# A change to a kernel

A Trainium2 kernel in Tile. Each change is traced through the code before it is run; then its result is given, and at the end why.

## The inputs

From the reference program:

~~~python
D_MODEL = 1024
BATCH = 1
SEQ = 2048
DEPTH = 2
DEC_BATCH = 1
DEC_SEQ = 64
PAST_LEN = 256
CHUNK = 64
HEAD_DIM = 64
N_HEADS_A = 16
N_KV_A = 2
WINDOW_A = 128
PAST_CHUNKS_A = WINDOW_A // CHUNK
N_HEADS_B = 16
PAST_CHUNKS_B = 8
REL_CLIP_B = 128
T5_BUCKETS = 32
T5_MAX_DIST = 128
WIDTH_A = N_HEADS_A * HEAD_DIM
WIDTH_B = N_HEADS_B * HEAD_DIM
IN_A = 2 * WIDTH_A + 2 * N_KV_A * HEAD_DIM
IN_B = 2 * WIDTH_B + 2 * N_HEADS_B * HEAD_DIM
EPS = 1e-6
NEG_INF = -1e30
kernel_name = 'hybrid_streaming_swa_sink_chunkband_step'
_drawn_inputs = setup_inputs
def setup_inputs(seed: int = 0) -> dict:
    key = jax.random.key(seed)
    ks = jax.random.split(key, 20)
    f32 = jnp.float32
    la = min(WINDOW_A, PAST_LEN)
    lb = min(PAST_CHUNKS_B * CHUNK, PAST_LEN)
    nrm = lambda k, shape, s=1.0: (jax.random.normal(k, shape, f32) * s).astype(f32)
    return {
        'x_prompt': nrm(ks[0], (BATCH, SEQ, D_MODEL)),
        'x_sample': nrm(ks[1], (DEC_BATCH, DEC_SEQ, D_MODEL)),
        'cache_k_a': nrm(ks[2], (DEC_BATCH, la, N_KV_A, HEAD_DIM)),
        'cache_v_a': nrm(ks[3], (DEC_BATCH, la, N_KV_A, HEAD_DIM)),
        'cache_k_b': nrm(ks[4], (DEC_BATCH, lb, N_HEADS_B, HEAD_DIM)),
        'cache_v_b': nrm(ks[5], (DEC_BATCH, lb, N_HEADS_B, HEAD_DIM)),
        't5_table': nrm(ks[6], (T5_BUCKETS, N_HEADS_A), 0.3),
        'norm_a': 1.0 + nrm(ks[7], (D_MODEL,), 0.02),
        'w_in_a': nrm(ks[8], (D_MODEL, IN_A), D_MODEL ** -0.5),
        'q_norm_a': 1.0 + nrm(ks[9], (HEAD_DIM,), 0.02),
        'k_norm_a': 1.0 + nrm(ks[10], (HEAD_DIM,), 0.02),
        'sinks_a': nrm(ks[11], (N_HEADS_A,), 0.5),
        'w_out_a': nrm(ks[12], (WIDTH_A, D_MODEL), WIDTH_A ** -0.5),
        'norm_b': 1.0 + nrm(ks[13], (D_MODEL,), 0.02),
        'w_in_b': nrm(ks[14], (D_MODEL, IN_B), D_MODEL ** -0.5),
        'q_norm_b': 1.0 + nrm(ks[15], (HEAD_DIM,), 0.02),
        'k_norm_b': 1.0 + nrm(ks[16], (HEAD_DIM,), 0.02),
        'rel_bias_b': nrm(ks[17], (N_HEADS_B, 2 * REL_CLIP_B + 1), 0.3),
        'w_out_b': nrm(ks[18], (WIDTH_B, D_MODEL), WIDTH_B ** -0.5),
    }
def setup_inputs(seed=0):
    import zlib
    import numpy as np
    out = dict(_drawn_inputs(seed))
    spreads = {}
    factors = {'t5_table': 2.804,
     'norm_a': 2.834,
     'q_norm_a': 8.0,
     'sinks_a': 64.0,
     'norm_b': 2.726,
     'q_norm_b': 8.0,
     'rel_bias_b': 4.377}
    for name, (base, spread) in spreads.items():
        noise = np.random.default_rng([zlib.crc32(name.encode()), seed]).standard_normal(out[name].shape)
        drawn = base * np.exp(spread * noise) if base else spread * noise
        out[name] = __import__('jax').numpy.asarray(drawn.astype(out[name].dtype))
    for name, factor in factors.items():
        out[name] = (out[name] * factor).astype(out[name].dtype)
    return out
~~~

## The kernel

This version passes the check below. Parts that the changes do not touch are left out, as marked.

~~~python
import math
from contextlib import ExitStack
import concourse.bass as bass
import concourse.tile as tile
from concourse import mybir
from concourse.masks import make_identity
from concourse._compat import with_exitstack
F32 = mybir.dt.float32
F32R = mybir.dt.float32r
F16 = mybir.dt.float16
I32 = mybir.dt.int32
AF = mybir.ActivationFunctionType
ALU = mybir.AluOpType
AX = mybir.AxisListType
P = 128
D = 1024
KC = 8
SEQ = 2048
TS = 64
TOK = SEQ + TS
UT = 256
NU = SEQ // UT
NT = SEQ // P
NO = 8
OT = TOK // NO
HD = 64
CA = 128
CB = 256
EPS = 1e-6
BIG = 1e30
VL = 383
WB = 3
XB = 4
XN = 7
MORE = 4.7
WN = 12
AVG_A = 5.02
AL, AP_ = 0.7, 4
BL, BP_ = 1.8, 4
FR = 0.6
KEEP = [1, 1] + [0] * (NU - 1)
PACE_B = 2.45
PACE_S = 2.9
QY = 1
NS = 4
HB, WB_, PB, VB = 2.0 ** 10, 2.0 ** 14, 2.0 ** 14, 16.0
LAG = 4
SQB = 4
HALF = 5 * 2 * P
TURNED = (0, 1)
TURNED_A = (1,)
# ... lines 52 to 84 left out
):
    nc = tc.nc
    cp = ctx.enter_context(tc.tile_pool(name="cp", bufs=1))
    sb = ctx.enter_context(tc.tile_pool(name="sb", bufs=2))
    pp = ctx.enter_context(tc.tile_pool(name="pp", bufs=2, space=bass.MemoryType.PSUM))
    dr = ctx.enter_context(tc.tile_pool(name="dr", bufs=1, space=bass.MemoryType.DRAM))
    uid = [0]
    def const(shape, name, dt=F32):
        return cp.tile(shape, dt, tag=name, name=name)
    def t(tag, shape, bufs=2, dt=F32):
        uid[0] += 1
        return sb.tile(shape, dt, tag=tag, name=f"{tag}_{uid[0]}", bufs=bufs)
    def psum(tag, cols, bufs, pool=None):
        uid[0] += 1
        return (pool or pp).tile([P, cols], F32, tag=tag, name=f"{tag}_{uid[0]}", bufs=bufs)
# ... lines 100 to 122 left out
    held = {}
# ... lines 124 to 146 left out
    S_W, C_B, G_B, C_T = (lambda h, i=i: scl[:, h, i : i + 1] for i in range(4))
    S_WO, S_OG, C_O = (scl[:, 8, i : i + 1] for i in range(3))
# ... lines 149 to 151 left out
    def scan_source(i):
        if i < 64:
            return w_in_b[i // 8, i % 8 // 2, :, i % 2, :]
        if i < 80:
            return w_o_b[(i - 64) // 8, i % 8 // 2, :, i % 2, :]
        return cv_b[2 * (i - 80) : 2 * (i - 80) + 2].rearrange("e p c h d -> p e (c h d)")
# ... lines 158 to 171 left out
    def times(dst, a, c):
        nc.vector.tensor_scalar(dst, a, c, 1.0, op0=ALU.mult, op1=ALU.mult)
    def largest(j, a, b):
        assert set(range(a, b)) <= set(scanned)
        nc.vector.tensor_reduce(
            top[:, j : j + 1], most[:, a:b], axis=AX.X, op=ALU.max, apply_absolute_value=True
        )
    def tp_bank():
        run_all("scales")
        return psum("tp", 512, 1)
    def run_all(name):
        while held[name]:
            bg.run(held[name].pop(0))
    def across(a, b):
        ps = tp_bank()
        for j in range(a, b):
            nc.tensor.transpose(ps[0:1, (j - a) * P : (j - a + 1) * P], top[:, j : j + 1], ident)
        nc.vector.tensor_reduce(
            row[:, a:b], ps[0:1, 0 : (b - a) * P].rearrange("p (j q) -> p j q", j=b - a),
            axis=AX.X, op=ALU.max,
        )
        nc.vector.tensor_scalar(row[:, a:b], row[:, a:b], 1e-12, 1.0, op0=ALU.max, op1=ALU.mult)
    def powers(m, e, r):
        nc.vector.tensor_scalar(
            e.bitcast(I32), m.bitcast(I32), 0x7F800000, None, op0=ALU.bitwise_and
        )
        nc.vector.reciprocal(r, e)
    def everywhere(h, o):
        ps = tp_bank()
        w = o.shape[1]
        nc.tensor.matmul(ps[:, 0:w], ones[0:1, 0:1].to_broadcast([1, P]), o, start=True, stop=True)
        def fn():
            nc.vector.tensor_copy(scl[:, h, 0:w], ps[:, 0:w])
            if h < 8:
                nc.vector.tensor_scalar(gsb[:, h], gain[:, 1, :], S_W(h), 1.0, op0=ALU.mult, op1=ALU.mult)
        held["scales"].append(bg.put(0.3, fn, True))
    def value_top(ws):
        for c, (w, _) in enumerate(ws[::2]):
            nc.vector.tensor_reduce(
                most[:, 80 + c : 81 + c], w.h[:, :, P:].bitcast(F32), axis=AX.XY, op=ALU.max,
                apply_absolute_value=True,
            )
        nc.vector.tensor_reduce(
            top[:, 10:11], most[:, 80:84], axis=AX.X, op=ALU.max, apply_absolute_value=True
        )
    def value_across():
        ps = tp_bank()
        nc.tensor.transpose(ps[0:1, 0:P], top[:, 10:11], ident)
        m, e, r, o = row[:, 40:41], row[:, 41:42], row[:, 42:43], row[:, 44:46]
        nc.vector.tensor_reduce(m, ps[0:1, 0:P], axis=AX.X, op=ALU.max)
        nc.vector.tensor_scalar(m, m, 1e-12, 1.0, op0=ALU.max, op1=ALU.mult)
        powers(m, e, r)
        times(o[:, 0:1], r, VB)
        times(o[:, 1:2], e, 0.5 / VB)
    def value_scales():
        ps = tp_bank()
        nc.tensor.matmul(
            ps[:, 0:2], ones[0:1, 0:1].to_broadcast([1, P]), row[:, 44:46], start=True, stop=True
        )
        nc.vector.tensor_copy(sva, ps[:, 0:2])
    def input_top(h):
        mv = most[:, 8 * h : 8 * h + 8]
        nc.vector.tensor_tensor(mv, mv, gain[:, 1, :], op=ALU.mult)
        largest(h, 8 * h, 8 * h + 8)
    def input_across(h):
        across(h, h + 1)
        e, r, o = row[:, 16:17], row[:, 17:18], row[:, 20:24]
        powers(row[:, h : h + 1], e, r)
        times(o[:, 0:1], r, WB_)
        times(o[:, 1:2], e, 1 / (HB * WB_))
        times(o[:, 3:4], e, 0.5 / (HB * WB_))
        nc.vector.scalar_tensor_tensor(
            o[:, 2:3], e, 1 / VB, o[:, 3:4],
            op0=ALU.mult, op1=ALU.mult,
        )
    def input_scales(h):
        everywhere(h, row[:, 20:24])
    def output_top():
        largest(8, 64, 80)
        largest(9, 80, 84)
# ... lines 252 to 267 left out
    def output_scales():
        everywhere(8, row[:, 32:35])
# ... lines 270 to 296 left out
    vec = dr.tile([2, 16, VL], F32, tag="vec", name="vec")
    skew = dr.tile([2, 16, P, VL], F32, tag="skew", name="skew")
    def behind(x, anchor):
        tc.add_manual_dep(
            x, anchor.name,
            mybir.DependencyInfo(mybir.DependencyClass.NoSync, mybir.DependencyReason.DATA),
            reason="order",
        )
    def bias_vectors_a():
        oh = held["oh"]
        ps = tp_bank()
        nc.tensor.matmul(ps[:16, :VL], tab[:32, :16], oh[:32, :VL], start=True, stop=True)
        held["va"] = va = t("row", [P, VL], 2)
        nc.vector.tensor_scalar(va[:16, :VL], ps[:16, :VL], -1.0, 1.0, op0=ALU.mult, op1=ALU.mult)
    def bias_vectors_b():
        held["vb"] = vb = t("res", [P, 2 * OT], 2)
        vr = t("res", [P, 2 * OT], 2)
        load(vr[:16, :257], rel_rev)
        nc.vector.memset(vb[:16, 0:127], 0.0)
        nc.vector.tensor_scalar(
            vb[:16, 127:383], vr[:16, 0:256], vr[:16, 0:1], -1.0, op0=ALU.subtract, op1=ALU.mult
        )
    def keep(layer):
        store(vec[layer], held[("va", "vb")[layer]][:16, :VL])
    held["heads"], held["row"] = [], []
    def spread_step():
        if held["row"]:
            layer, h, row = held["row"].pop()
            behind(store(skew[layer, h], row).ins, held["last"])
        if held["heads"]:
            layer, h = held["heads"].pop(0)
            row = t("row", [P, VL], 2)
            behind(load(row, vec[layer, h].partition_broadcast(P)).ins, held["last"])
            held["row"].append((layer, h, row))
    BT = const([P, 3 * 640], "BT")
    def bias_tile(layer, head):
# ... lines 333 to 342 left out
        nc.gpsimd.memset(near[0:64, 192:256], BIG)
        if layer == 0 or head < 3:
            nc.gpsimd.memset(b[64:128, 0:64], BIG)
        return b
# ... lines 347 to 360 left out
    def copy_caches(i):
        dst, src, n = (
            (ka_s, ck_a_rows[0], 64), (va_s, ck_a_rows[1], 64),
            (kb_s, ck_b_rows[0], 192), (vb_s, ck_b_rows[1], 192),
        )[i]
        behind(store(dst[0:n, :], src[64 : 64 + n, :]).ins, held["last"])
    units = [(u, UT, [(2 * u, 0, P), (2 * u + 1, P, P)]) for u in range(NU)]
    units.append((NU, TS, [(NT, 0, TS)]))
    order = units[:-2] + [units[-1], units[-2]]
    og = [dr.tile([P, KC, TOK], F32, tag=n, name=n) for n in ("oga", "ogb")]
    x1 = dr.tile([P, KC, TOK], F32, tag="x1", name="x1")
    xs = [dr.tile([P, 2 * KC * TOK], dt, tag=n, name=n) for n, dt in (("xsa", F32), ("xsb", F16))]
    def wide(x):
        return x if x.dtype == F16 else x.bitcast(F32)
    class Item:
        pass
    class Background:
        def __init__(self):
            self.queue, self.anchors, self.cost, self.lazy = [], {}, 0.0, False
            self.tick = 0
        def put(self, cost, fn, urgent=False, lazy=False, weights=False, after=None, wait=1):
            it = Item()
            it.fn, it.cost, it.urgent, it.weights, it.after = fn, cost, urgent, weights, after
            it.wait, it.born = wait, self.tick
            if urgent:
                self.queue.insert(sum(q.urgent for q in self.queue), it)
            else:
                self.queue.append(it)
            self.cost += cost
            if not (self.lazy or lazy):
                self.run(it)
            return it
        def anchor(self, *instructions):
            for r in instructions:
                self.anchors[r.ins.engine] = r.ins
        def run(self, it):
# ... lines 397 to 407 left out
            for x in traced[start:]:
                a = self.anchors.get(x.engine)
                if a is not None and self.lazy:
                    tc.add_manual_dep(
# ... lines 412 to 415 left out
        def drain(self, budget, most=KC):
            for it in list(self.queue):
                if budget <= 0:
                    break
                if it.fn is None or it.weights and most == 0:
                    continue
                if it.after is not None and it.after.fn is not None:
                    continue
                if self.tick < it.wait + (it.after.tick if it.after is not None else it.born):
                    continue
                most -= it.weights
                budget -= it.cost
                self.run(it)
        def share(self, least, parts, few):
            self.tick += 1
            left = sum(it.weights for it in self.queue)
            self.drain(max(least, self.cost / parts), 1 if left <= few else 2)
    bg = Background()
    held["rest"], held["ends"], held["scales"] = [], [], []
    def load_weights(g, *specs, scale=None):
# ... lines 436 to 438 left out
        for src, C in specs:
            J = 512 // C
# ... lines 441 to 492 left out
        def emit(m=len(chunks)):
            while len(raws) < min(WB + spare, len(chunks)):
                fetch()
            for _ in range(min(m, len(todo))):
                i, w = todo.pop(0)
                w.item = bg.put(0.66, split(i, w), lazy=filler.n > 0, weights=True)
        return ws, fetch, emit
    def weights_of(w, k):
        wt, j = w[k]
        bg.run(wt.item)
        return wt.h[:, j, :], wt.l[:, j, :]
    def parts_of(xx, T, joint):
        if joint:
            return xx[:, : 4 * T].rearrange("p (k s) -> p k s", k=2), None
        v = xx[:, : 4 * T].rearrange("p (e k s) -> p e k s", e=2, k=2)
        return v[:, 0], v[:, 1]
# ... lines 509 to 511 left out
    ):
# ... lines 513 to 516 left out
        def kept(c):
            return cache[:, o * 2 * KC + 4 * c * T : o * 2 * KC + 4 * (c + 1) * T]
        def place(c):
            if dt == F32R:
                return t("xx", [P, 4 * OT], XN, dt)
            if c % 2 == 0:
                x.pair = t("xx", [P, 8 * OT], XN, dt)
            return x.pair[:, 4 * T * (c % 2) : 4 * T * (c % 2 + 1)]
# ... lines 525 to 538 left out
        def fetch():
            c = len(raws)
            if c < 4:
                raw = t("xraw", [P, 2 * OT], XB)
                rv = raw[:, : 2 * T].rearrange("p (k s) -> p k s", k=2)
                held["last"] = load(rv, src[:, 2 * c : 2 * c + 2, o : o + T]).ins
                raws.append(rv)
# ... lines 546 to 599 left out
        for c in range(4):
            x.items.append(bg.put(0.52, split(c), lazy=lead is not None and c == 3))
            if squares:
                x.squares.append(bg.put(0.7, square(c), lazy=lead is not None and c > 0))
        return x
    rr = [const([P, NT + 1], f"rms{l}") for l in range(2)]
    def token_scales(unit, x, ps):
        for q, q2 in zip(x.items, x.squares):
            bg.run(q)
            bg.run(q2)
        part = x.sum[0]
        _, T, tiles = unit
        sums_to_scales(0, tiles[0][0], [part[:, i * P : (i + 1) * P] for i in range(len(tiles))], ps)
# ... lines 613 to 626 left out
    def token_rows(unit):
        _, T, tiles = unit
        ps = tp_bank()
        for i, (tt, _, _) in enumerate(tiles):
            nc.tensor.matmul(
                ps[:, i * P : (i + 1) * P], rr[1][:, tt : tt + 1].to_broadcast([P, P]), ident,
                start=True, stop=True,
            )
        rows = t("rows", [P, UT], 1)
        nc.vector.tensor_scalar(rows[:, :T], ps[:, :T], HB, 1.0, op0=ALU.mult, op1=ALU.mult)
        return rows
# ... lines 638 to 657 left out
    def project(tile_, xc, w, C, res, ps=None):
        tt, t0, n = tile_
        if ps is None:
            in_banks(1)
            ps = psum("pj", 512, 2)
            held["pj"].append([])
        for k in range(KC):
            wh, wl = weights_of(w, k)
# ... lines 666 to 680 left out
    def evacuate(layer, tt, n, ps, C, G, b=None):
        a = t("pa", [P, 384], 4)
        pieces = [(a[:, : C - G], ps[:, : C - G])]
        if G:
            out = a
            if b is None:
                b = t("pb", [P, 256], 5)
                out = a, b
            pieces.append((b[:, :G], ps[:, C - G : C]))
        else:
            out = a
        sc = rr[layer][:, tt : tt + 1]
        for dst, src in pieces:
            if n == P:
                held["evac"] = nc.scalar.activation(dst, src, AF.Identity, scale=sc).ins
            else:
                nc.scalar.activation(dst[:n], src[n:], AF.Identity, scale=sc[n:])
        if n < P:
            for dst, src in pieces:
                nc.vector.scalar_tensor_tensor(
                    dst[:n], src[:n], sc[:n], dst[:n], op0=ALU.mult, op1=ALU.add
                )
        return out
    def evacuate_a(tt, ps, C, G):
        a = t("pa", [P, 384], 4)
        b = t("pb", [P, 256], 5) if G else a[:, P : 2 * P]
        sc = rr[0][:, tt : tt + 1]
        w = 2 * P if G else P
        sq = t("sq", [P, 256], SQB)
        nc.scalar.activation(sq[:, :w], ps[:, :w], AF.Square, scale=sc)
        held["evac"] = nc.scalar.activation(b[:, : C - w], ps[:, w:C], AF.Identity, scale=sc).ins
        return a, b, norm_ps(P, ps[:, :w], sq, a[:, :w], sc)
    def evacuate_b(hp, tt, ps, g):
        a = t("pa", [P, 384], 4)
        direct = tt not in (1,)
        if direct:
            sq = t("sq", [P, 256], SQB)
            nc.scalar.activation(sq, ps[:, 0:256], AF.Square, scale=C_B(hp))
        if tt >= NT - 4 or not direct:
            o = 256 * direct
            w = 384 if tt >= NT - 4 else 256
            nc.scalar.activation(a[:, o:w], ps[:, o:w], AF.Identity, scale=C_B(hp))
        c = VB / (HB * WB_)
        v = ps[:, 256:384].rearrange("p (h d) -> p h d", d=HD)
        vh = held["VH"][:, tt]
        nc.scalar.activation(vh[:, :, 0:HD], v, AF.Identity, scale=c)
        def low():
            nc.vector.scalar_tensor_tensor(
                vh[:, :, HD:P], v, c, vh[:, :, 0:HD], op0=ALU.mult, op1=ALU.subtract
            )
        held["rest"].append(bg.put(0.2, low, True, wait=2))
        e = t("sq", [P, 256], SQB)[:, 0:P]
        src = ps[:, 384:512]
        if tt in (1,):
            nc.scalar.copy(g, src)
            src = g
        nc.scalar.activation(e, src, AF.Tanh, scale=C_T(hp))
        def product():
            nc.vector.scalar_tensor_tensor(g, e, 1.0, src, op0=ALU.add, op1=ALU.mult)
        last = [bg.put(0.2, product, True, wait=1 + 1)]
        if tt not in (1,):
            held["pj"][-1] += last
        if not direct:
            return a, head_norm(P, a[:, 0:256], apart=True) + last
        return a, norm_ps(P, ps[:, 0:256], sq, a[:, 0:256], C_B(hp)) + last
    def norm_ps(n, src, sq, dst, by):
        H = src.shape[1] // HD
        w = H * HD
        fv = t("f", [P, 4], 4)[:n, :H]
        def sums():
            nc.vector.tensor_reduce(
                fv, sq[:n, :w].rearrange("p (h d) -> p h d", d=HD), axis=AX.X, op=ALU.add
            )
            nc.gpsimd.tensor_tensor(fv, fv, small[:n, :H], op=ALU.add)
            nc.gpsimd.tensor_tensor(fv, fv, mhalf[:n, :H], op=ALU.pow)
        def scale():
            nc.vector.scalar_tensor_tensor(
                dst.rearrange("p (h d) -> p h d", d=HD), src.rearrange("p (h d) -> p h d", d=HD), by,
                fv.unsqueeze(2).to_broadcast([n, H, HD]), op0=ALU.mult, op1=ALU.mult,
            )
        first = bg.put(0.1 * H, sums, True)
        second = bg.put(0.1 * H, scale, True, after=first)
        held["pj"][-1].append(second)
        return [first, second]
    held["pj"] = []
    def in_banks(n):
        while len(held["pj"]) > n:
            for it in held["pj"].pop(0):
                bg.run(it)
    def evacuate_sample(hp, ps, g):
        a = t("pa", [P, 384], 4)
        lo, hi = halves
        pieces = [
            (a[lo, 0:128], 0), (a[hi, 0:128], 128), (a[lo, 256:384], 256),
            (g[lo, 0:HD], 384), (g[hi, 0:HD], 384 + HD),
        ]
        sc = C_B(hp)
        low = t("res", [P, 2 * OT], 2)[lo, 0:512]
        nc.scalar.activation(low, ps[hi], AF.Identity, scale=sc[hi])
        def sums():
            for d, c in pieces:
                w = d.shape[1]
                nc.vector.scalar_tensor_tensor(
                    d, ps[lo, c : c + w], sc[lo], low[:, c : c + w], op0=ALU.mult, op1=ALU.add
                )
            split_v(TS, a[lo, 256:384], VS[:, 2])
        return a, bg.put(1.6, sums, True)
    def head_norm(n, src, spread=True, apart=False):
        H = src.shape[1] // HD
        f = []
        def squares():
            sq = t("sq", [P, 256], SQB)
            f.append(t("f", [P, 4], 4))
            fv = f[0][:n, :H]
            if spread:
                f.append(sq)
                nc.gpsimd.tensor_tensor(sq[:n, : H * HD], src, src, op=ALU.mult)
                if not apart:
                    sums()
                return
            for h in range(H):
                c = slice(h * HD, (h + 1) * HD)
                nc.vector.tensor_tensor_reduce(
                    out=sq[:n, c], in0=src[:, c], in1=src[:, c], op0=ALU.mult, op1=ALU.add,
                    scale=1.0, scalar=HD * EPS, accum_out=fv[:, h : h + 1],
                )
            nc.gpsimd.tensor_tensor(fv, fv, mhalf[:n, :H], op=ALU.pow)
        def sums():
            fv = f[0][:n, :H]
            nc.vector.tensor_reduce(
                fv, f[1][:n, : H * HD].rearrange("p (h d) -> p h d", d=HD), axis=AX.X, op=ALU.add
            )
            nc.gpsimd.tensor_tensor(fv, fv, small[:n, :H], op=ALU.add)
            nc.gpsimd.tensor_tensor(fv, fv, mhalf[:n, :H], op=ALU.pow)
        def scale():
            fv = f[0][:n, :H]
            sv = src.rearrange("p (h d) -> p h d", d=HD)
            nc.vector.tensor_tensor(sv, sv, fv.unsqueeze(2).to_broadcast([n, H, HD]), op=ALU.mult)
        first = bg.put(0.15 * H - 0.1 * apart, squares, True)
        if not apart:
            return [first, bg.put(0.1 * H, scale, True)]
        second = bg.put(0.1 * H, sums, True, after=first)
        return [first, second, bg.put(0.1 * H, scale, True, after=second)]
    def gate(n, g, apart=False):
        e = []
        def curve():
            W = g.shape[1]
            e.append(t("sq", [P, 256], SQB))
            nc.scalar.activation(e[0][:n, :W], g, AF.Tanh, scale=0.5)
            if not apart:
                product()
        def product():
            W = g.shape[1]
            nc.vector.scalar_tensor_tensor(g, e[0][:n, :W], 1.0, g, op0=ALU.add, op1=ALU.mult)
        if not apart:
            return [bg.put(0.3, curve)]
        first = bg.put(0.2, curve)
        return [first, bg.put(0.2, product, after=first, wait=2)]
    def split_v(n, src, vt):
        sv = src.rearrange("p (h d) -> p h d", d=HD)
        nc.scalar.copy(vt[:n, :, 0:HD], sv)
        nc.gpsimd.tensor_tensor(vt[:n, :, HD:P], sv, vt[:n, :, 0:HD].bitcast(F32), op=ALU.subtract)
    def store_kv(layer, rows, kn, v, kdst, vdst, after=None):
        def fn():
            ko = t("ko", [P, 2 * HD], 1)
            nc.gpsimd.tensor_tensor(ko[rows], kn, kgr[rows, layer, :], op=ALU.mult)
            if layer:
                held["later"].append(lambda: (store(kdst, ko[rows]), store(vdst, v)))
            else:
                store(kdst, ko[rows])
                store(vdst, v)
        return bg.put(0.1, fn, after=after)
    def split_at(x, c):
        return x[:, :c], x[:, c:]
    KA = const([P, SEQ], "KA", F16)
    KB = const([P, SEQ], "KB", F16)
    V16, ring = split_at(t("values", [P, 4 * NT * P], 1, F16), 2 * NT * P)
    VT = V16.rearrange("p (a b c) -> p a b c", b=2, c=P)
    held["ring"] = 0
    KSA = const([P, CB + TS], "KSA", F32R)
    KSB = const([P, CB + TS], "KSB", F32R)
    VS = const([P, 3, 2, P], "VS", F32R)
    def split_to(dst_hi, dst_lo, src, scale=None):
        if scale is None:
            a = nc.scalar.copy(dst_hi, src)
            b = nc.vector.tensor_tensor(dst_lo, src, wide(dst_hi), op=ALU.subtract)
        else:
            a = nc.scalar.activation(dst_hi, src, AF.Identity, scale=scale)
            b = nc.vector.scalar_tensor_tensor(
                dst_lo, src, scale, wide(dst_hi), op0=ALU.mult, op1=ALU.subtract
            )
        return a, b
    def load_cache(ktsrc, vsrc, C, both, asked=None):
        st = t("res", [P, 2 * OT], 2)
        raw, r2, rv = st[:, 0:256], st[:, 128:256], st[:, 256:512]
        load(raw[:, :C], ktsrc)
        if both:
# ... lines 878 to 890 left out
    def transpose(out, in_):
        n = in_.shape[0]
        nc.tensor.transpose(out, in_, ident[:n, :n])
    halves = [slice(0, 64), slice(64, 128)]
    QS = const([P, 4, P], "QS", F32R)
    Q2 = [const([P, 512], f"q2_{i}", F16) for i in range(2)]
    turn = [0]
    def zero(x):
        nc.gpsimd.memset(x.bitcast(F32), 0.0)
# ... lines 900 to 903 left out
    def low_queries():
        turn[0] += 1
        return Q2[turn[0] % 2]
    held["chain"], held["v"] = [], []
    class Filler:
        def __init__(self):
            self.jobs, self.n, self.gen, self.done, self.total = [], -1, None, 0.0, 0.0
            self.attending = False
        def add(self, prefetch, weights, gen, early=3):
            j = Item()
            j.prefetch, j.weights, j.gen, j.early = prefetch, weights, gen, early
            self.jobs.append(j)
        def step(self):
            if self.gen is None:
                self.n += 1
                if self.n >= len(self.jobs):
                    return False
                if self.n == 0:
                    self.x = self.jobs[0].prefetch()
                    self.jobs[0].weights()
                for q in self.x.items:
                    bg.run(q)
                if self.n + 1 < len(self.jobs):
                    nxt = self.jobs[self.n + 1]
                    self.x = nxt.prefetch()
                    if nxt.weights is not None:
                        nxt.weights()
                for nxt in self.jobs[self.n + 2 : self.n + 4]:
                    if nxt.weights is not None and nxt is self.jobs[min(self.n + nxt.early, len(self.jobs) - 1)]:
                        nxt.weights(WN - 8)
                run_all("rest")
                self.gen = self.jobs[self.n].gen()
            c = next(self.gen, None)
            if c is None:
                self.gen = None
                return self.step()
            self.done += c
            if not self.attending:
                bg.tick += 1
                bg.drain(FR * c)
            return True
        def to(self, mark):
            while self.done < mark - 0.01 and self.step():
                pass
    filler = Filler()
    finished = {}
    def layer_a():
        items = []
        st = Item()
        st.w, st.x, st.bias, st.emit = {}, {}, {}, {}
        def add_unit(qd, place, unit):
            u, T, tiles = unit
            mine = []
            for tl in tiles:
                it = Item()
                it.qd, it.unit, it.tile, it.ready, it.todo = qd, unit, tl, False, []
                mine.append(it)
            items.extend(mine)
            def prefetch():
                lead = None
                if qd == 0 and u == 0:
                    (st.wkv, st.w[0]), lead, st.emit[0] = load_weights(0, (w_kv_a, 256), (w_qg_a[0], 512))
                cache = None if qd < KEEP[u] else xs[0]
                sums = qd == 0 and u < 2
                st.x[qd, u] = x = load_act(x0, u * UT, T, sums, T == TS, lead, cache, qd > KEEP[u])
                if qd == 0 and u > 2:
                    for later in order[place + 1 : place + 2]:
                        row_scales(later)
                if qd == 0 and u == 0:
                    constants()
                return x
            def weights(*m):
                if qd not in st.emit:
                    (st.w[qd],), _, st.emit[qd] = load_weights(0, (w_qg_a[qd], 512))
                st.emit[qd](*m)
                if qd == 0:
                    for q in st.x[0, 0].squares:
                        bg.run(q)
            def take_kv(it, ps):
                tt, t0, n = it.tile
                last = u == NU
                it.kv = pr = evacuate(0, tt, n, ps, 256, 0)
                kn, v = pr[:n, 0:128], pr[:n, 128:256]
                if last:
                    split_v(n, v, VS[:, 1])
                else:
                    held["v"].append((VT[:, tt], v.rearrange("p (h d) -> p h d", d=HD)))
                if u == 1 and it is mine[0]:
                    value_scales()
                while u and held["v"]:
                    vt, vv = held["v"].pop(0)
                    split_to(vt[:, :, 0:HD], vt[:, :, HD:P], vv, sva[:, 0:1])
                it.knorm = head_norm(n, kn, False)
                if last:
                    it.knorm.append(store_kv(0, slice(0, n), kn, v, ka_s[64:128, :], va_s[64:128, :]))
                elif tt == NT - 1:
                    it.knorm.append(store_kv(0, slice(0, n), kn, v, ka_p, va_p))
            def take_qg(it, ps):
                tt, t0, n = it.tile
                if n == P and (qd or 0 and unit is not order[0]):
                    it.pr, it.gate, norm = evacuate_a(tt, ps, 512, 256)
                else:
                    it.pr, it.gate = evacuate(0, tt, n, ps, 512, 256)
                    norm = head_norm(n, it.pr[:n, 0:256], qd > 0)
                it.todo += norm + gate(n, it.gate[:n])
                it.ready = True
            def both(gens):
                left, c = list(gens), [0.0] * len(gens)
                while left:
                    for g in list(left):
                        try:
                            yield next(g)
                        except StopIteration as e:
                            c[left.index(g)] = e.value
                            left.remove(g)
                return c
            def first():
                xc = st.x.pop((qd, u))
                pk = [psum("o", 512, 1), psum_a("sa", 512, 4)]
                kvs, qgs = [[], []], [[], []]
                yield from both([project(it.tile, xc, st.wkv, 256, o, ps) for it, o, ps in zip(mine, kvs, pk)])
                bias_vectors_a()
                keep(0)
                yield 2 * 3 * 256 / 2400
                for i, c in enumerate(both([project(it.tile, xc, st.w[qd], 512, o) for it, o in zip(mine, qgs)])):
                    if i == 5:
                        value_top(st.wkv)
                    if i == 7:
                        token_scales(unit, xc, tp_bank())
                        for it, o in zip(mine, kvs):
                            take_kv(it, o[0])
                    yield c
                for it, o in zip(mine, qgs):
                    take_qg(it, o[0])
                value_across()
                held["first"] = held["evac"]
                st.bias[0] = spread_first()
                held["heads"] += [(0, h) for h in range(4, 16)]
                yield 2 * 3 * 512 / 2400
            def gen():
                xc = st.x.pop((qd, u))
                heads_up = qd == 0 and unit is order[-1]
                if heads_up:
                    for it in mine:
                        out = []
                        c = yield from project(it.tile, xc, st.wkv, 256, out)
                        take_kv(it, out[0])
                        yield c
                for it in mine:
                    if qd == 0 and not heads_up:
                        out = []
                        c = yield from project(it.tile, xc, st.wkv, 256, out)
                        if u == 1 and it is mine[0]:
                            token_scales(unit, xc, psum("o", 512, 1))
                        take_kv(it, out[0])
                        if u == 1:
                            row_scales(order[it.tile[0]])
                        yield c
                    out = []
                    c = yield from project(it.tile, xc, st.w[qd], 512, out)
                    take_qg(it, out[0])
                    if place:
                        spread_step()
                    if it is mine[-1]:
                        if qd == 2 and place == 0:
                            bias_vectors_b()
                            keep(1)
                            held["heads"] += [(1, h) for h in range(16)]
                    yield c
            for it in mine:
                filler.total += 8 * (2 if it.tile[2] < P else 3) * (512 if qd else 768) / 2400
                it.mark = filler.total
            if qd == 0 and u == 0:
                mine[0].mark = filler.total
            if qd == 0 and unit is order[-1]:
                mine[0].mark += 8 * 3 * 256 / 2400
            filler.add(prefetch, weights if place == 0 else None, first if qd == 0 and u == 0 else gen, 3 * (qd > 1))
        for qd in range(4):
            for place, unit in enumerate(order[2:5] + order[:2] + order[5:] if qd == 1 else order):
                add_unit(qd, place, unit)
        def keys(it):
            for q in it.knorm:
                bg.run(q)
            tt, t0, n = it.tile
            tp = psum_a("sa", 512, 4)[:, :n]
            transpose(tp, it.kv[:n, 0:128])
            gk = (kf, ksc)[it.unit[0] == NU][:, 0:1]
            if it.unit[0] == NU:
                kd = [a[:, CA : CA + TS] for a in (KSA, KSB)]
            else:
# ... lines 1094 to 1137 left out
        def lows(it):
            d1, d2, src, gq = it.low
            for hh, rows in enumerate(halves):
                nc.vector.scalar_tensor_tensor(
                    d2[hh], src[hh], gq[rows, 0:1], wide(d1[hh][rows]),
                    op0=ALU.mult, op1=ALU.subtract,
                )
            for hh, rows in enumerate(halves):
                if it in items[:1] + items[-3:]:
                    nc.scalar.activation(d1[hh][halves[1 - hh]], src[hh], AF.Identity, scale=gq[rows, 0:1])
                else:
                    load(wide(d1[hh][halves[1 - hh]]), wide(d1[hh][rows]))
        def scores(it):
# ... lines 1151 to 1161 left out
            K = (KA, KB)[kv]
            if u == NU:
                K = (KSA, KSB)[kv]
# ... lines 1165 to 1174 left out
            for h in range(4):
                if h % 2 == 0:
                    S = psum_a("sa", 512, 4)
# ... lines 1178 to 1225 left out
        def turn_a(it):
            if it.unit[0] == NU:
                return
            it.pt = t("pt", [P, 2 * HALF], 2, F16)[:, : it.two.shape[1]]
            nc.sync.dma_start_transpose(it.pt.rearrange("p (c q) -> p c q", q=P), it.two)
        def values_a(it):
# ... lines 1232 to 1235 left out
            if heads:
                PT = psum_a("sa", 512, 4)
# ... lines 1238 to 1259 left out
        def values(it):
# ... lines 1261 to 1267 left out
            for c, (vt, kn) in enumerate(it.vts):
                PT = psum_a("sa", 512, 4)
# ... lines 1270 to 1275 left out
        def outputs(it):
# ... lines 1277 to 1279 left out
            O = psum("o", 512, 1)
# ... lines 1281 to 1295 left out
        def pipeline():
            N = len(items)
            for i in range(-3, N + 1):
# ... lines 1299 to 1322 left out
                filler.to(end)
                assert i + 3 >= N or items[i + 3].ready
        return pipeline
    def gate_t(GT, n, scale=0.5):
        run_all("ends")
        J = GT.shape[1]
        gt = t("gt", [P, 256], 1)
        gtv = gt[:, : J * n].rearrange("p (j s) -> p j s", j=J)
        nc.scalar.activation(gtv, GT, AF.Identity, scale=scale)
        return gtv
    held["later"] = []
    def finish_pairs(Ov, gtv, n, dst, key=None):
        J = gtv.shape[1]
# ... lines 1336 to 1339 left out
        def fn():
            for hh, rows in enumerate(halves):
                nc.vector.tensor_tensor(o1v[rows], Ov[0:64, :, hh, :], o1v[rows], op=ALU.add)
            nc.gpsimd.tensor_tensor(o1v, gtv, o1v, op=ALU.mult)
            if key:
                held["later"].append(last)
            else:
                store(dst, o1v)
        def last():
            store(dst, o1v)
            finished[key] = finished.get(key, 0) + 1
        if key:
            held["ends"].append(bg.put(0.8, fn, True))
        else:
            fn()
    def layer_b():
# ... lines 1356 to 1358 left out
        def add_unit(hp, unit):
# ... lines 1360 to 1365 left out
            def prefetch():
                for j in range(NO):
                    assert finished["x1", j] == 2 or j * OT >= u * UT + T
                rows = None if hp else token_rows(unit)
                st.x[hp, u] = x = load_act(
                    x1, u * UT, T, False, T == TS, None, xs[1], hp > 0, F16, rows
                )
                return x
            def weights(*m):
                while held["chain"]:
                    held["chain"].pop(0)()
                if hp not in st.emit:
                    (st.w[hp],), _, st.emit[hp] = load_weights(1, (w_in_b[hp], 512), scale=gsb[:, hp])
                st.emit[hp](*m)
            def gen():
# ... lines 1381 to 1389 left out
                for e, (tt, t0, n) in enumerate(tiles):
# ... lines 1391 to 1393 left out
                    if last:
                        pr, sums = evacuate_sample(hp, out[0], it.gate[:, e])
                        it.prs.append(pr)
                        v, kn = pr[:n, 256:384], pr[n:, 0:128]
                        norm = head_norm(P, pr[:, 0:128], apart=True)
                        it.todo += [sums] + norm + gate(P, it.gate[:, e, 0:HD], True)
                        it.todo.append(
                            store_kv(1, slice(n, P), kn, v, kb_s[192:256, cols], vb_s[192:256, cols], norm[-1])
# ... lines 1402 to 1424 left out
        for hp in range(8):
            for unit in order:
                add_unit(hp, unit)
        def direct(it):
            return it.unit[0] >= NU - 2 or it in its[-2:]
        def queries(it):
            for q in it.todo:
# ... lines 1432 to 1456 left out
            def copies():
                for hh, rows in enumerate(halves):
                    held["copy"] = load(wide(q1[hh][halves[1 - hh]]), wide(q1[hh][rows])).ins
            if u == 1:
                load_cache(ckt_b[it.hp], cv_b[it.hp], CB, True, asked)
            if not direct(it):
                held["later"].append(copies)
            def low(hh, rows):
                def fn():
                    nc.vector.scalar_tensor_tensor(
                        q2[hh][rows], qt[hh], gq[rows], wide(q1[hh][rows]),
                        op0=ALU.mult, op1=ALU.subtract,
                    )
                    nc.vector.scalar_tensor_tensor(
                        kd[hh][halves[1 - hh]], kt[hh], gk[rows], wide(kd[hh][rows]),
                        op0=ALU.mult, op1=ALU.subtract,
                    )
                return fn
            it.todo = [bg.put(1.0, low(hh, rows), True) for hh, rows in enumerate(halves)]
        def scores(it, i, h):
            u, T, tiles = it.unit
# ... lines 1478 to 1488 left out
            S = psum_b("sb", 1024, 2)
# ... lines 1490 to 1522 left out
            def curve():
                ex = nc.scalar.activation(
                    p[:n, :nk], p[:n, :nk], AF.Exp,
                    scale=-1.0, bias=it.nm[:n, c : c + 1], accum_out=it.sm[:n, c : c + 1],
                )
                bg.anchor(ex)
                if turned(it, h):
                    parts(it, i, h, p, nk // P)
                if u == NU:
                    inverse(it, n, w)
# ... lines 1533 to 1552 left out
        def turned(it, h):
            return it.unit[0] != NU and h in TURNED
        def parts(it, i, h, p, m):
            held["turn"] = r = (held["turn"] + 1) % 3
            it.two = it.two if i else {}
            it.two[i] = two = held["two"][:, 5 * r : 5 * r + m]
            pv = p.rearrange("p (c q) -> p c q", q=P)[:, :m]
            hi = nc.scalar.copy(two[:, :, 0, :], pv)
            lo = nc.gpsimd.tensor_tensor(two[:, :, 1, :], pv, two[:, :, 0, :], op=ALU.subtract)
            bg.anchor(hi)
            it.two[i] = two.rearrange("p c l q -> p (c l q)")
        def turn_p(it, i, h, two):
            if i == 0:
                it.ph[h] = t("pt", [P, 2 * HALF], 2, F16)
            m = two.shape[1]
            turn = nc.sync.dma_start_transpose(
                it.ph[h][:, HALF * i : HALF * i + m].rearrange("p (c q) -> p c q", q=P), two
            )
            behind(turn.ins, held["copy"])
        def values(it, i, h, short):
# ... lines 1573 to 1583 left out
            PT = psum_b("sb", 1024, 2)
# ... lines 1585 to 1595 left out
        def then(it, i, h):
# ... lines 1597 to 1603 left out
            if (i, h) == (1, 1):
                it.inverse = bg.put(0.8, lambda: inverse(it, P, 4), True)
            if turned(it, h):
                two = it.two[i]
# ... lines 1608 to 1610 left out
        def o_bank():
            run_all("rest")
            run_all("ends")
            return psum("o", 512, 1)
        def sample_outputs(it):
            O = tp_bank()
            for c in range(3):
                vs = VS[:, c].rearrange("p h d -> p (h d)")
                nc.tensor.matmul(O[:, 0:256], it.ph[0][:, c, 0:P], vs, start=c == 0, stop=False)
                nc.tensor.matmul(O[:, 0:256], it.pl[0][:, c, 0:P], vs, start=False, stop=c == 2)
            it.o = o = t("o1", [P, 256])[:, 0:HD]
            for hh, r in enumerate(halves):
                nc.scalar.copy(o[r], O[r, hh * P : hh * P + HD])
            for hh, r in enumerate(halves):
                nc.vector.tensor_tensor(o[r], O[r, hh * P + HD : (hh + 1) * P], o[r], op=ALU.add)
            nc.gpsimd.tensor_tensor(o, it.G[:, 0:HD], o, op=ALU.mult)
        def sample_turned(it):
            tp = tp_bank()
            transpose(tp[0:HD, 0:P], it.o)
            o = t("o1", [P, 256])[:, 0:TS]
            for hh, r in enumerate(halves):
                nc.scalar.activation(o[r], tp[0:HD, hh * TS : (hh + 1) * TS], AF.Identity, scale=0.5)
            store(og[1][:, it.hp, SEQ:TOK], o)
            finished[1, NU] = finished.get((1, NU), 0) + 1
# ... lines 1635 to 1663 left out
        def gates(it):
            u, T, tiles = it.unit
            n = tiles[0][2]
            bg.run(it.inverse)
            GT = psum_b("sb", 1024, 2)
            for e, (_, t0, _) in enumerate(tiles):
                transpose(GT[:, t0 : t0 + n], it.G[:n, e * P : (e + 1) * P])
            it.gt = gate_t(GT[:, :T].rearrange("p (j s) -> p j s", j=1), T, G_B(it.hp))
        def finish(it):
            u, T, tiles = it.unit
            finish_pairs(
                it.O[:, : 2 * T].rearrange("p (j e s) -> p j e s", j=1, e=2),
                it.gt,
                T,
                og[1][:, it.hp : it.hp + 1, u * UT : u * UT + T],
                (1, u),
            )
        def products(it, h):
            u, T, tiles = it.unit
            ta, tb = tiles[0][0], tiles[1][0]
            VH = held["VH"]
# ... lines 1685 to 1688 left out
            def product(x, low, start=False, stop=False):
                vt, c, q0, q1_ = x
                p = (it.ph, it.pl)[low][h]
                nc.tensor.matmul(it.O[:, h * T + q0 : h * T + q1_], vt, p[:, c, q0:q1_], start=start, stop=stop)
            def begin():
                if h == 0:
                    it.O = o_bank()
                product(full[0], 0, start=True)
                product(short[0], 0)
            def rest():
                if h == 1:
                    gates(it)
                for y, x in enumerate(full):
                    if y:
                        product(x, 0)
                    product(x, 1, stop=y == last)
                if h == 1:
                    finish(it)
# ... lines 1707 to 1710 left out
        def flush():
            later, held["later"] = held["later"], []
            for fn in later:
                fn()
        def pipeline():
# ... lines 1716 to 1744 left out
            for x, it in enumerate(its):
# ... lines 1746 to 1749 left out
                if x + 2 < len(its):
                    near = its[x + 2].mark
                    if its[x + 1].unit[0] == NU or its[x + 2].unit[0] == NU:
                        near += MORE
                    end = max(its[x + 2].mark, min(end, its[x + 3].mark - 1.0 if x + 3 < len(its) else end))
                def goal(s):
                    filler.to(c0 + min((end - c0) * s / (2 * len(heads)), (near - c0) * s / NS))
                for y, (i, h) in enumerate(heads):
# ... lines 1758 to 1771 left out
                    if not sample and y == QY and x + 1 < len(its):
                        queries(its[x + 1])
                        near = 1e9
                assert x + 2 >= len(its) or its[x + 2].ready
            while todo:
                filler.to(filler.done + 2.6)
# ... lines 1778 to 1782 left out
    cut = 15 * P
    def sums(a, b):
        if "sums" not in held:
            held["sums"] = t("row", [P, VL], 2)
        assert b <= 6 * P or "scored" in held
        if b <= cut:
            c = (a + 4 * P) % cut
            return BT[:, c : c + b - a]
        return held["sums"][:, a - cut : b - cut]
    def sum_squares(first, o, rv):
        s2 = t("p", [P, 640], 3)[:, : 2 * OT].rearrange("p (k s) -> p k s", k=2)
        nc.scalar.activation(s2, rv, AF.Square)
        ends = sorted({o, o + OT} | {x for x in (cut - 4 * P, cut) if o < x < o + OT})
        for a, b in zip(ends, ends[1:]):
            dst, x = sums(a, b), s2[:, :, a - o : b - o]
            nc.vector.tensor_tensor(dst, x[:, 0] if first else dst, x[:, 1], op=ALU.add)
            if not first:
                nc.vector.tensor_tensor(dst, dst, x[:, 0], op=ALU.add)
    def block_scales(o):
        tiles = [tt for tt in range(NT) if o < (tt + 1) * P <= o + OT]
        if o + OT == TOK:
            nc.vector.tensor_copy(sums(TOK, TOK + TS), sums(SEQ, TOK))
            tiles.append(NT)
        sums_to_scales(1, tiles[0], [sums(tt * P, (tt + 1) * P) for tt in tiles], psum("o", 512, 1))
    def output_jobs(layer, half, xin, xout):
        st = Item()
        st.x, st.emit, st.res = {}, None, None
        def residual(j, c):
            rv = t("res", [P, 2 * OT], 2).rearrange("p (k s) -> p k s", k=2)
            load(rv, xin[:, c : c + 2, j * OT : (j + 1) * OT])
            return rv
        def weights(*m):
            while held["chain"]:
                held["chain"].pop(0)()
            if st.emit is None:
                (st.w,), _, st.emit = load_weights(
                    None, ((w_o_a, w_o_b)[layer][half], 512), scale=(None, S_WO)[layer]
                )
            st.emit(*m)
        def add_unit(j):
            o = j * OT
            def prefetch():
                for u, T, tiles in units:
                    if u * UT < o + OT and u * UT + T > o:
                        assert finished[layer, u] == (4 * len(tiles), 8)[layer]
                st.x[j] = x = load_act(og[layer], o, OT, dt=(F32R, F16)[layer], scale=(None, S_OG)[layer])
                if half == 0 and j == 0:
                    st.res = residual(0, 0)
                return x
            def gen():
                oc = st.x.pop(j)
                w = st.w
                for m in range(4):
                    if m % 2 == 0:
                        c = 4 * half + m
                        rv, st.res = st.res or residual(j, c), None
                    ps = psum("pj", 512, 2)
                    for k in range(KC):
                        oh, ol = (a[:, k % 2, :] for a in oc.parts[k // 2])
# ... lines 1842 to 1873 left out
    with tc.manual_schedule(engines={mybir.EngineType.PE}):
# ... lines 1875 to 1880 left out
        with tc.tile_pool(name="pa", bufs=4, space=bass.MemoryType.PSUM) as scores_pool[0]:
            attend_a()
        with tc.tile_pool(name="pb", bufs=2, space=bass.MemoryType.PSUM) as scores_pool[0]:
# ... lines 1884 to 1886 left out
_OUTS = [
# ... lines 1888 to 1897 left out
def _t5_onehot():
    import numpy as np
    rel = np.arange(VL) - 255
    n = np.abs(rel)
    lim = [12, 16, 23, 32, 46, 64, 91]
    large = 8 + np.sum(n[:, None] >= np.array(lim)[None, :], axis=1)
    b = np.where(rel > 0, 16, 0) + np.where(n < 8, n, large)
    oh = np.zeros((32, VL), np.float32)
    oh[b, np.arange(VL)] = 1.0
    return oh
def kernel(**inputs):
# ... lines 1909 to 1914 left out
    def kblocks(w):
        n = w.shape[1]
        return w.reshape(4, 2, P, n).transpose(0, 2, 1, 3)
# ... lines 1918 to 1972 left out
    for name, arr in ins.items():
        arr = np.ascontiguousarray(arr)
        arrays[f"in_{name}_dram"] = arr
        args.append(
            nc.dram_tensor(f"in_{name}_dram", arr.shape, _mybir.dt.from_np(arr.dtype), kind="ExternalInput").ap()
        )
    for i, shape in enumerate(_OUTS):
        args.append(nc.dram_tensor(f"out_{i}_dram", shape, _mybir.dt.float32, kind="ExternalOutput").ap())
# ... lines 1981 to 1989 left out
~~~

## The check

Each version is built for the chip and then run in the instruction-level simulator with its race detector on. The run must end, and the outputs must be finite and agree with the reference within bounds. A version can fail by a data race, a semaphore race, a deadlock, NaN or inf, wrong values, a read of memory that it has not written, or a refusal by the build. The simulator fills memory that was never written with NaN and refuses most reads of bytes that still belong to an earlier tile. Tile gives a tile its slot at its first write; tiles of one tag take their slots in the order in which the code first writes them, while other ready work may be reordered; a deadlock over slots is found when the kernel is built. The race detector takes semaphore waits and drains, with what follows from them, as order. Queue order serves between TensorE's matmuls and transposes, except in the row-tile case below; on another engine it does not order a compute instruction's write after an earlier compute instruction's read, whatever the distance. It also counts as data races, when nothing orders them, two engines on one PSUM bank and 32-partition quadrant, reads included; two matmuls from different row tiles of one tiling mode into one bank and quadrant; and two Pool instructions in which different Q7 cores both read or both write the same 16 partitions, the cores being counted from each operand's start partition. A wait on an engine's compute instruction covers its earlier compute instructions. Most reads of SBUF or PSUM bytes last written under another tensor's name are refused, padding included.

## Change 1, to the kernel above

~~~diff
--- before.py
+++ after.py
@@ -784,7 +784,9 @@
                     d, ps[lo, c : c + w], sc[lo], low[:, c : c + w], op0=ALU.mult, op1=ALU.add
                 )
             split_v(TS, a[lo, 256:384], VS[:, 2])
-        return a, bg.put(1.6, sums, True)
+        later = bg.put(1.6, sums, True, wait=2)
+        held["pj"][-1].append(later)
+        return a, later
     def head_norm(n, src, spread=True, apart=False):
         H = src.shape[1] // HD
         f = []
~~~

### Trace

1. The diff has one hunk, at the end of `evacuate_sample`. The item `sums` was put with `bg.put(1.6, sums, True)` and returned. It is now put with `wait=2`, bound to `later`, appended to `held["pj"][-1]`, and returned. Touched: the PSUM "pj" bank `ps` (tag "pj", 512 columns, 2 buffers), SBUF tile `low` (tag "res", 2 buffers), `a` (tag "pa"), `g`, `VS[:, 2]`, and the background queue. No shape or index changes.

2. What does `wait=2` do? `put` stores `it.wait, it.born = wait, self.tick`. `drain` skips an item while `self.tick < it.wait + it.born` when `after` is None. The default was 1, so drain may now take the item one tick later. `bg.run(it)` called directly is not gated by the tick. The delay only moves when drain picks it.

3. Is `held["pj"][-1]` the list of this bank? `project` with `ps is None` runs `in_banks(1)`, allocates `psum("pj", 512, 2)` and appends `[]`. Then `evacuate_sample(hp, out[0], ...)` follows that projection in `gen`. `evacuate_b` uses the same idiom: `held["pj"][-1] += last`. If the sample's `project` call passed its own `ps`, the last list would belong to an earlier bank; that call line is left out. An empty `held["pj"]` is excluded in any case, because `in_banks(n)` pops only while the length exceeds n with n = 1, and layer A has appended many lists.

4. Bank reuse, by hand. Sample projection k takes bank slot s and list L_k = []; the hunk gives L_k = [later]. Projection k+1 runs `in_banks(1)`: before its append the length is at most 2, say [L_{k-1}, L_k], so L_{k-1} is popped and run, leaving [L_k]. It then takes the other slot and appends L_{k+1}. Projection k+2 pops L_k and runs `later`, and only then allocates slot s. The reads of `ps[lo, ...]` are therefore traced before the new tile's first write. The old code leaned on the drain or on `it.todo` for this; the append strengthens it.

5. Is an item run twice harmful? `it.todo += [sums] + norm + ...` in `gen` also holds it, and `queries` loops `for q in it.todo`. `drain` tests `it.fn is None`, `weights_of` calls `bg.run` repeatedly on the same items, and `run_all` and `token_scales` call it on items that may already have run. `evacuate_b` already puts `second` in both `held["pj"]` and the returned list. The body of `run` is left out in part, yet the printed uses need it to pass over a finished item.

6. Order among the sample's items: does `head_norm(P, pr[:, 0:128], apart=True)` run before `sums` writes `a`? Its `squares` item is urgent, put after `sums`, with `after` None and wait 1. Previously both became eligible on the same tick, `sums` first by queue position. Put at tick τ, at τ+1 drain finds τ+1 < 2+τ for `sums` and continues past it, then reaches `squares`: τ+1 < 1+τ is false, so it runs if budget is left. `squares` emits `nc.gpsimd.tensor_tensor(sq[:n, : H * HD], src, src, op=ALU.mult)` over `a[:, 0:128]`, all 128 partitions.

7. Who has written `a[:, 0:128]` by then? In `evacuate_sample` the only writers are the pieces `(a[lo, 0:128], 0)` and `(a[hi, 0:128], 128)`, both inside `sums`. The activation before it writes `low`, not `a`. So `a` is a fresh "pa" tile without a write when `squares` is traced.

8. Can something run `sums` earlier? `in_banks` waits for two later projections. `queries` comes later, just before attention. `bg.lazy` could make `put` run at once: `if not (self.lazy or lazy): self.run(it)`. Once lazy, nothing is immediate; the setting line is left out, but the tick machinery exists for lazy operation, and `evacuate_b` depends on it.

9. Does drain reach `squares` at τ+1? `Filler.step` adds a tick and drains `FR * c` per yield when not attending; `share` adds a tick and drains at least `least`. Urgent items stand at the front, and the loop stops only once budget is at or below 0. Skipping `sums` costs nothing, leaving its 1.6 of budget for `squares` (0.3 - 0.1 = 0.2). Older urgent items could exhaust one tick's budget, but the sample recurs for eight `hp`, so one hit suffices.

10. `gate(P, it.gate[:, e, 0:HD], True)` has the same hazard: `curve` reads `g`, whose pieces `sums` writes, though it is not urgent. `store_kv` follows `norm[-1]`.

11. The forecast: the extra tick lets `squares` read the tile `a` ahead of its first write in `sums`. Tile gives a slot at first write, so the read meets an unwritten tile, at build or in the simulator; the unwritten-read letter fits best, with NaN behind it. The bank reuse is closed by `in_banks`.

Verdict before the run: it reads memory that it has not written, or goes out of bounds (chance of passing: 10 in 100).

### Result

The version read memory that it had not written, or went out of bounds.

~~~text
RuntimeError: Attempt to read data for sbuf tensor pa_2625_13205 (id: 2070) accessed memory that's potentially conflicting with
  - pa_2539_12759 (line 96, id: 2005)
~~~

## Trying a fix

Steps 6 and 7 found it: `pa_2625_13205` (id 2070) is the sample's `a`, read by `squares` ahead of `later`; its slot still carries `pa_2539_12759` (id 2005), allocated at line 96. Step 10's `curve` has the same slip, so both need `later` as predecessor.

~~~diff
--- before.py
+++ after.py
@@ -788,5 +788,5 @@
         held["pj"][-1].append(later)
         return a, later
-    def head_norm(n, src, spread=True, apart=False):
+    def head_norm(n, src, spread=True, apart=False, after=None):
         H = src.shape[1] // HD
         f = []
@@ -819,10 +819,10 @@
             sv = src.rearrange("p (h d) -> p h d", d=HD)
             nc.vector.tensor_tensor(sv, sv, fv.unsqueeze(2).to_broadcast([n, H, HD]), op=ALU.mult)
-        first = bg.put(0.15 * H - 0.1 * apart, squares, True)
+        first = bg.put(0.15 * H - 0.1 * apart, squares, True, after=after)
         if not apart:
             return [first, bg.put(0.1 * H, scale, True)]
         second = bg.put(0.1 * H, sums, True, after=first)
         return [first, second, bg.put(0.1 * H, scale, True, after=second)]
-    def gate(n, g, apart=False):
+    def gate(n, g, apart=False, after=None):
         e = []
         def curve():
@@ -837,5 +837,5 @@
         if not apart:
             return [bg.put(0.3, curve)]
-        first = bg.put(0.2, curve)
+        first = bg.put(0.2, curve, after=after)
         return [first, bg.put(0.2, product, after=first, wait=2)]
     def split_v(n, src, vt):
@@ -1398,6 +1398,6 @@
                         it.prs.append(pr)
                         v, kn = pr[:n, 256:384], pr[n:, 0:128]
-                        norm = head_norm(P, pr[:, 0:128], apart=True)
-                        it.todo += [sums] + norm + gate(P, it.gate[:, e, 0:HD], True)
+                        norm = head_norm(P, pr[:, 0:128], apart=True, after=sums)
+                        it.todo += [sums] + norm + gate(P, it.gate[:, e, 0:HD], True, sums)
                         it.todo.append(
                             store_kv(1, slice(n, P), kn, v, kb_s[192:256, cols], vb_s[192:256, cols], norm[-1])
~~~

`drain` now passes over `squares` and `curve` until the item writing `a` and `g` has run, and `it.todo` already lists that item first for `queries`. The delayed write and the PSUM append stay. The chain shifts by a tick or two, which could disturb slots of "sq", "res" or "pa"; no allocation count changes, and `in_banks` still bounds the delay. Other callers keep `after=None`, so a pass is likely. Chance of passing: 85 in 100.

The patched version passed the check.

The pass confirms that the two `after` links suffice with `wait=2` and the `held["pj"]` entry kept; the link on `curve` was not tested alone, and the patched version was not run on a chip. It cures the fault by ordering the readers behind the writer. Given up: `squares` and `curve` starting in `drain` on the same tick as `sums`, since their own wait counts from its run. `in_banks` bounds only `later`, not the readers behind it.

## Why change 1 failed

The rule that decides the case is in `drain`: an item that is not ready is skipped and the loop goes on, so place in the queue orders two items only when both are ready; an `after` link orders them in `drain` at any tick. Before the change, equal waits and the earlier place of `sums` protected the read.

A chip would be harmed too, though not run: the norm would be taken from an older tile's data and would scale the sample's queries and keys wrongly.

The trace in hindsight. The forecast was right in its kind of failure. Steps 6 and 7 decided it, and they hold. Step 10 named a second hazard, `curve` reading `g` before `sums`; the message shows only the "pa" tile, so no run isolated it, and the patched version links it too. Steps 3, 5 and 8 rested on left-out lines: the sample's `project` call, the body of `run` and the setting of `lazy`. The patch rests on the body of `run` too, which must clear `fn` and record `tick` for the links to work. The failure fits the lazy queue assumed in step 8, since immediate runs would have written `a` first. The pass of the patched version, which keeps the `held["pj"]` entry, agrees with step 4's bank order. The message does not say which instruction read the tile; that it was `squares` follows from the code.

To carry over. When a queued item that writes a tile is given a longer wait, check every item queued after it that reads the tile: without an `after` link, or a wait at least as long and a later place in the queue, a queue that skips unready items can run the reader first.
